# A change to a kernel

A Trainium2 kernel in Tile. Each change is traced through the code before it is run; then its result is given, and at the end why.

## The inputs

From the reference program:

~~~python
D_MODEL = 1024
BATCH = 1
SEQ = 256
DEPTH = 2
N_MIXERS = 4
GROUP_WIDTH = D_MODEL // N_MIXERS
HEAD_DIM = 64
N_HEADS = GROUP_WIDTH // HEAD_DIM
D_FF = ((8 * D_MODEL // 3 + 127) // 128) * 128
CONV_WIDTH = 3
CHUNK = 128
ROPE_BASE = 10000.0
RET_DECAY_EXP0 = 5
RWKV_W_RANK = 32
RWKV_A_RANK = 32
RWKV_G_RANK = 64
RWKV_COLS = 3 * GROUP_WIDTH + 2 * RWKV_W_RANK + 2 * RWKV_A_RANK + RWKV_G_RANK
MLSTM_COLS = 4 * GROUP_WIDTH + 4 * N_HEADS
P_TOTAL = 3 * GROUP_WIDTH + 4 * GROUP_WIDTH + RWKV_COLS + MLSTM_COLS
RMS_EPS = 1e-6
RWKV_GN_EPS = 64e-5
kernel_name = 'hybrid_parallel_mixer_encoder'
_first_inputs = setup_inputs
_narrow_inputs = setup_inputs
~~~

The reference program's inputs, by name, type and shape:

~~~text
x: float32 [1, 256, 1024]
norm_g: float32 [2, 6, 1024]
ffn_w_gate: float32 [2, 2, 1024, 2816]
ffn_w_up: float32 [2, 2, 1024, 2816]
ffn_w_down: float32 [2, 2, 2816, 1024]
w_in: float32 [2, 1024, 3792]
w_out: float32 [2, 1024, 1024]
conv_w: float32 [2, 3, 256]
conv_b: float32 [2, 256]
ret_decay_logit: float32 [2, 2, 4]
rwkv_mu: float32 [2, 960]
rwkv_w0: float32 [2, 2, 256]
rwkv_w2: float32 [2, 2, 32, 256]
rwkv_a0: float32 [2, 2, 256]
rwkv_a2: float32 [2, 2, 32, 256]
rwkv_g2: float32 [2, 64, 256]
rwkv_k_k: float32 [2, 256]
rwkv_k_a: float32 [2, 256]
rwkv_r_k: float32 [2, 4, 64]
rwkv_ln_w: float32 [2, 256]
rwkv_ln_b: float32 [2, 256]
mlstm_i_bias: float32 [2, 2, 4]
mlstm_f_bias: float32 [2, 2, 4]
mlstm_norm_w: float32 [2, 256]
~~~

## The kernel

This version passes the check below. Parts that the changes do not touch are left out, as marked.

~~~python
from contextlib import ExitStack, contextmanager, nullcontext
import numpy as np
import concourse.bass as bass
import concourse.tile as tile
from concourse import mybir
from concourse._compat import with_exitstack
F32 = mybir.dt.float32
F32R = mybir.dt.float32r
BF16 = mybir.dt.bfloat16
AF = mybir.ActivationFunctionType
ALU = mybir.AluOpType
AX = mybir.AxisListType
PSUM = bass.MemoryType.PSUM
P = 128
S = 256
D = 1024
DEPTH = 2
DFF = 2816
NFB = DFF // P
H = 4
HD = 64
L = 64
RMS_EPS = 1e-6
GN_EPS = 64e-5
EMH = 0.6065306597126334
_CSPEC = [
# ... lines 27 to 29 left out
_COFF = {}
# ... lines 31 to 34 left out
NCST = _o
# ... lines 36 to 59 left out
def _rel():
    d = np.arange(384)[None] - np.arange(P)[:, None] - 128
    return np.concatenate([np.maximum(d, 0), np.maximum(-d, 0)], 1).astype(np.float32)
_PSPEC = [
# ... lines 64 to 66 left out
_POFF = {}
# ... lines 68 to 71 left out
NPAR = _o
_Z = {"cb": 0, "cc": 256, "ch": 512, "rq": 768, "rk": 1024, "rv": 1280, "rg": 1536, "zw": 1792,
      "mq": 2752, "mk": 3008, "mv": 3264, "mo": 3520, "mi": 3776, "mf": 3784}
def _rng(a, n):
    return list(range(a, a + n))
def _blocks():
    zw = _Z["zw"]
    wl, al, gl = zw + 768, zw + 832, zw + 896
    b = [_rng(zw + 128 * i, 128) for i in range(6)]
    b.append(_rng(wl, 64) + _rng(al, 32) + _rng(_Z["mi"], 8) + [-1] * 24)
    b.append(_rng(gl, 64) + _rng(al + 32, 32) + _rng(_Z["mf"], 8) + [-1] * 24)
    return b
@with_exitstack
def tile_encoder(ctx: ExitStack, tc: tile.TileContext, x_in, wffn, win, wout, gains, params, idn, cst, rel, out, dbg=None):
    nc = tc.nc
    dbg = dbg or {}
    kp = ctx.enter_context(tc.tile_pool(name="kp", bufs=1))
    rawp = ctx.enter_context(tc.tile_pool(name="rawp", bufs=4))
    wp = ctx.enter_context(tc.tile_pool(name="wp", bufs=8))
    bigp = ctx.enter_context(tc.tile_pool(name="bigp", bufs=1))
    sp = ctx.enter_context(tc.tile_pool(name="sp", bufs=2))
    ps = ctx.enter_context(tc.tile_pool(name="ps", bufs=1, space=PSUM))
    PD, PA, PY = 2, 2, 3
    V, A, G, T = nc.vector, nc.scalar, nc.gpsimd, nc.tensor
    def tt(out, a, b, op, eng=V):
        eng.tensor_tensor(out=out, in0=a, in1=b, op=op)
    def mul(out, a, b, eng=V):
        tt(out, a, b, ALU.mult, eng)
    def add(out, a, b, eng=V):
        tt(out, a, b, ALU.add, eng)
    def sub(out, a, b, eng=V):
        tt(out, a, b, ALU.subtract, eng)
    def ts(out, a, s1, op0, s2=None, op1=None):
        if op1 is None:
            V.tensor_scalar(out=out, in0=a, scalar1=s1, scalar2=None, op0=op0)
        else:
            V.tensor_scalar(out=out, in0=a, scalar1=s1, scalar2=s2, op0=op0, op1=op1)
    def stt(out, a, s, b, op0, op1):
        V.scalar_tensor_tensor(out=out, in0=a, scalar=s, in1=b, op0=op0, op1=op1)
    def act(out, a, f, **kw):
        return A.activation(out, a, f, **kw)
    def red(out, a, op=ALU.add):
        V.tensor_reduce(out=out, in_=a, axis=AX.X, op=op)
    def f(a):
        return a.bitcast(F32)
    def k4(shape, dt=F32, name="k4"):
        return bigp.tile(shape, dt, tag="k4", bufs=13, name=name)
    def m4(shape, dt=F32, name="m4"):
        return bigp.tile(shape, dt, tag="m4", bufs=13, name=name)
    def w4(shape, dt=F32R, name="w4"):
        return wp.tile(shape, dt, tag="w4", name=name)
    def s2(name, shape=(P, 2, S), dt=F32):
        return sp.tile(list(shape), dt, tag="s2", bufs=6, name=name)
    def s1(name, shape=(P, S), dt=F32):
        return sp.tile(list(shape), dt, tag="s1", bufs=4, name=name)
    def a1(name, shape=(P, S), dt=F32):
        return sp.tile(list(shape), dt, tag="a1", bufs=3, name=name)
    def dump(name, ap):
        if name in dbg:
            nc.sync.dma_start(out=dbg[name], in_=ap)
    x = [[kp.tile([P, 512], F32, name=f"x{tk}{h}") for h in range(2)] for tk in range(2)]
    def load_x(tk, h):
        nc.sync.dma_start(out=x[tk][h], in_=x_in[tk * P:(tk + 1) * P, h * 512:(h + 1) * 512])
    ident = kp.tile([P, P], F32, name="ident")
    lg = kp.tile([P, DEPTH, 16], F32, name="lg")
    nhalf = kp.tile([P, 8], F32, name="nhalf")
    G.memset(nhalf, -0.5)
    misc = kp.tile([P, 3], F32, name="misc")
# ... lines 140 to 142 left out
    C = kp.tile([P, NCST], F32, name="C")
    pair = kp.tile([P, 8], F32R, name="pair")
    par, dv = {}, {}
    def c_(n):
        o, w = _COFF[n]
        return C[:, o:o + w]
    SB = [[kp.tile([P, 2, 2, L], F32, name=f"SB{d}{i}") for i in range(2)] for d in range(2)]
# ... lines 150 to 152 left out
    def p_(l, n):
        o, w = _POFF[n]
        return par[l][:, o:o + w]
    def load_small(l):
# ... lines 157 to 167 left out
        t = par[l] = sp.tile([P, NPAR], F32, tag="par", bufs=1, name=f"par{l}")
        nc.sync.dma_start(out=t, in_=params[l])
        t = dv[l] = sp.tile([P, 30], F32, tag="dv", bufs=2, name=f"dv{l}")
# ... lines 171 to 176 left out
    @contextmanager
    def held(*ins):
        with ExitStack() as c:
            for i in ins:
                c.enter_context(tc.issue_after(i.ins))
            yield
    class Stream:
        def __init__(self, dram, name, hold=None, first=False, order=None):
            self.hold, self.first, self.order = hold or {}, first, order
            self.dram, self.name, self.i, self.n = dram, name, 0, dram.shape[1] // 1024
            self.raw = None
        def next(self, pool=None):
            r = rawp.tile([P, 1024], F32, tag="raw", name=f"{self.name}raw{self.i}")
            n = 2 if self.first and self.i < 2 else 1
            for c in range(n):
                o, w = (self.order[self.i] if self.order else self.i) * 1024, 1024 // n
                self.dma = nc.sync.dma_start(out=r[:, c * w:(c + 1) * w], in_=self.dram[:, o + c * w:o + (c + 1) * w])
            if self.first and self.i == 1:
                load_x(1, 0)
                load_x(1, 1)
            new = pool or (w4, w4)
            hi = new[0]([P, 1024], F32R, name=f"{self.name}hi{self.i}")
            lo = new[1]([P, 1024], F32R, name=f"{self.name}lo{self.i}")
            n = 2 if self.i < SPLITC else 1
            with held(*self.hold.get(self.i, ())):
                for c in range(n):
                    cs = slice(c * 1024 // n, (c + 1) * 1024 // n)
                    act(hi[:, cs], r[:, cs], AF.Copy)
                    sub(lo[:, cs], r[:, cs], f(hi[:, cs]))
            self.i += 1
            return hi, lo
    TERMS = ((0, 0), (0, 1), (1, 0))
    def gain(l, i):
        t = k4([P, D], name=f"gain{l}_{i}")
        nc.scalar.dma_start(out=t, in_=gains[l, i:i + 1, :].broadcast_to([P, D]))
        return t
    def rstd(ms, n, name):
        r = sp.tile([P, 8], F32, tag="rstd", bufs=4, name=name)
        tt(r[:, 0:n], ms, nhalf[:, 0:n], ALU.pow, G)
        return r
    def new_xt(l, i):
        new = m4 if i == 2 else k4
        return [new([P, 2, 2, S], F32R, name=f"XT{l}_{i}{q}") for q in range(4)]
    def xt(XT, k, a):
        return XT[k // 2][:, k % 2, a, :]
    def xt2(XT, k):
        return XT[k // 2][:, k % 2, :, :]
    def norm_t(XT, g, tk, tag, hold=()):
        st = sp.tile([P, 3], F32, tag="st", bufs=4, name="st")
        xg = k4([P, D], name="xg")
        for h in range(2):
            hs = slice(h * 512, (h + 1) * 512)
            jk = sp.tile([P, 512], BF16, tag="jk", bufs=1, name="jk")
            with held(*hold):
                act(jk, x[tk][h], AF.Square, scale=1.0 / 32.0, accum_out=st[:, h:h + 1])
            if h == 1:
                stt(st[:, 2:3], st[:, 0:1], RMS_EPS, st[:, 1:2], ALU.add, ALU.add)
                r = rstd(st[:, 2:3], 1, "r_n")
            mul(xg[:, hs], x[tk][h], g[:, hs])
        scaled = V.tensor_scalar(out=xg[:, 0:512], in0=xg[:, 0:512], scalar1=r[:, 0:1], scalar2=None, op0=ALU.mult)
        scaled2 = act(xg[:, 512:1024], xg[:, 512:1024], AF.Copy, scale=r[:, 0:1])
        def turn():
            for q in range(2):
                part(q)
            return (scaled, scaled2), ends
        ends = []
        def part(q):
            pt = ps.tile([P, 4, P], F32, tag=tag, bufs={"d": PD, "a": PA, "y": PY}[tag], name="pt")
            for k in range(4):
                T.transpose(pt[:, k, :], xg[:, (q * 4 + k) * P:(q * 4 + k + 1) * P], ident)
            for j in range(2):
                t = XT[2 * q + j]
                hi, src = t[:, :, 0, tk * P:(tk + 1) * P], pt[:, 2 * j:2 * j + 2, :]
                ends[:] = (act(hi, src, AF.Copy),
                           V.tensor_tensor(out=t[:, :, 1, tk * P:(tk + 1) * P], in0=src, in1=f(hi), op=ALU.subtract))
        return turn
    def norm_first(XT, gT, tk, hold=()):
        st = sp.tile([P, 3], F32, tag="st", bufs=4, name="st")
        xs = k4([P, D], name="xs")
        for h in range(2):
            jk = sp.tile([P, 512], BF16, tag="jk", bufs=1, name="jk")
            with held(*hold):
                act(jk, x[tk][h], AF.Square, scale=1.0 / 32.0, accum_out=st[:, h:h + 1])
        stt(st[:, 2:3], st[:, 0:1], RMS_EPS, st[:, 1:2], ALU.add, ALU.add)
        r = rstd(st[:, 2:3], 1, "r_n")
        scaled = V.tensor_scalar(out=xs[:, 0:512], in0=x[tk][0], scalar1=r[:, 0:1], scalar2=None, op0=ALU.mult)
        act(xs[:, 512:1024], x[tk][1], AF.Copy, scale=r[:, 0:1])
        def turn():
            pts = [ps.tile([P, 4, P], F32, tag="y", bufs=PY, name="pt") for i in range(2)]
            for k in range(8):
                T.transpose(pts[k % 2][:, k // 2, :], xs[:, k * P:(k + 1) * P], ident)
            for k in range(8):
                hi, lo = (xt(XT, k, a)[:, tk * P:(tk + 1) * P] for a in range(2))
                src, gk = pts[k % 2][:, k // 2, :], gT[:, k:k + 1]
                ends[:] = (act(hi, src, AF.Copy, scale=gk),
                           V.scalar_tensor_tensor(out=lo, in0=src, scalar=gk, in1=f(hi), op0=ALU.mult, op1=ALU.subtract))
            return (scaled,), ends
        ends = []
        return turn
    def resid(g, yt, tk, half, store):
        c = 2.0 if half else 1.0
        st = sp.tile([P, 3], F32, tag="st3", bufs=4, name="st3")
        for h in range(2):
            jk = sp.tile([P, 512], BF16, tag="jk", bufs=1, name="jk")
            act(jk, yt[h], AF.Square, scale=c / 32.0, accum_out=st[:, h:h + 1])
        yg = k4([P, D], name="yg")
        mul(yg[:, 0:512], yt[0], g[:, 0:512])
        stt(st[:, 2:3], st[:, 0:1], c * c * RMS_EPS, st[:, 1:2], ALU.add, ALU.add)
        r = rstd(st[:, 2:3], 1, "r_y")
        mul(yg[:, 512:1024], yt[1], g[:, 512:1024])
        for i, c in enumerate((slice(0, 512), slice(512, 768), slice(768, 1024)) if store else (slice(0, 512), slice(512, 1024))):
            xs = x[tk][c.start // 512][:, c.start % 512:c.start % 512 + c.stop - c.start]
            stt(xs, yg[:, c], r[:, 0:1], xs, ALU.mult, ALU.add)
            if store:
                (nc.scalar if i == 1 else nc.sync).dma_start(out=out[tk * P:(tk + 1) * P, c], in_=xs)
    def ytiles(name):
        return [[ps.tile([P, 512], F32, tag="a" if a and b and PY < 4 else "y", bufs=PA if a and b and PY < 4 else PY, name=f"{name}_{a}{b}") for b in range(2)] for a in range(2)]
    def rowgemm(yt, hT, wd, tk, first, last):
        for i, (a, b) in enumerate(TERMS):
            for h in range(2):
                T.matmul(yt[h], lhsT=hT[:, a, tk * P:(tk + 1) * P], rhs=wd[b][:, h * 512:(h + 1) * 512],
                         start=first and i == 0, stop=last and i == 2)
    def colgemm_y(dst, w, XT, hold=None):
        n = 0
        for k in range(8):
            for a, b in TERMS:
                with tc.issue_after(hold.ins) if hold and n == 0 else nullcontext():
                    T.matmul(dst, lhsT=w[a][:, k * P:(k + 1) * P], rhs=xt(XT, k, b), start=n == 0, stop=n == 23)
                n += 1
            if k % KD == KD - 1:
                yield 0.32 * KD
    TA, TB, TC, SG = 4, 2, 5, 2
    NPRO, NEPI, SPLITC, WARM, W_FIN, ZW = 3, 7, 4, 6, 6.0, 2
    RATIO, RATIO2, W_PREP, W_INV, GRAIN, R1, R2, WQ, QG, KD = 0.8, 0.6, 8, 12, 0.8, 1.4, 1.2, 0.12, 8, 2
    def ffn(hold, l, j, XT, before2, ahead, after, first, last, mix_next):
        st = Stream(wffn[l, j], f"f{l}{j}_", hold, first)
        ws, hts, nb = {}, {}, [0]
        def fetch_ab(fb):
            new = (m4, m4) if fb == 2 or (fb == 1 and hold is None) else None
            ws[fb] = [st.next(new), st.next(new)]
        def fetch_d(fb):
            n = fb - (NFB - NEPI)
            new = (k4, m4)
            if n >= 0 and not last:
                if mix_next:
                    new = (m4, m4) if n < 4 else (k4, m4) if n == 4 else (k4, k4)
                else:
                    new = (k4, m4) if n < 3 else (m4, m4)
            ws[fb].append(st.next(new))
        def new_ht(fb):
            if fb >= NFB - 3:
                hts[fb] = sp.tile([P, 2, S], F32R, tag="d2", bufs=3, name="hT")
            else:
                hts[fb] = s2("hT", dt=F32R)
        def half_block(fb, tk, inside=None):
            wa, wb = ws[fb][:2]
            pg = ps.tile([P, 2, P], F32, tag="d", bufs=PD, name="pgh")
# ... lines 334 to 346 left out
        def half_fin(fb, tk, h):
            ph = ps.tile([P, P], F32, tag="o", bufs=1, name="ph")
            T.transpose(ph, h, ident)
            hT = hts[fb]
            act(hT[:, 0, tk * P:(tk + 1) * P], ph, AF.Copy)
            sub(hT[:, 1, tk * P:(tk + 1) * P], ph, f(hT[:, 0, tk * P:(tk + 1) * P]))
        def block(fb, inside=None):
            wa, wb = ws[fb][:2]
            gu = []
            for u in range(2):
                tag = "ddo"[nb[0] % 3]
                nb[0] += 1
                pg = ps.tile([P, 2, S], F32, tag=tag, bufs={"d": PD, "o": 1}[tag], name="pg")
# ... lines 360 to 380 left out
        def rows(fbs, tk):
            for h in range(2):
                for fb in fbs:
                    for i, (a, b) in enumerate(TERMS):
                        ins = T.matmul(y[tk][h], lhsT=hts[fb][:, a, tk * P:(tk + 1) * P], rhs=ws[fb][2][b][:, h * 512:(h + 1) * 512],
                                       start=fb == 0 and i == 0, stop=fb == NFB - 1 and i == 2)
            return ins
        halves = 2 if first else NPRO
        turn = None
        hh = []
        for fb in range(NPRO):
# ... lines 392 to 400 left out
        for fb in range(NPRO):
# ... lines 402 to 429 left out
        for fb in range(fb0, NFB - 4):
# ... lines 431 to 442 left out
        for fb in range(NFB - 3, NFB):
# ... lines 444 to 447 left out
        for fb in range(NFB - 4, NFB - 1):
            rows([fb], 0)
        end0 = rows([NFB - 1], 0)
        turn = after(0, y[0])
        with held(end0):
            for n, fb in enumerate(range(NFB - NEPI, NFB - SG)):
                rows([fb], 1)
                if n == TA and turn:
                    turn()
            rows(range(NFB - SG, NFB), 1)
        return y, {2: done[1:], 3: done[1:]}, mid
    def split_out(dst, src_ps):
        act(dst[:, 0], src_ps, AF.Copy)
        sub(dst[:, 1], src_ps, f(dst[:, 0]))
    def mixers(hold, l, XT, before2, ahead, after):
        st = Stream(win[l], f"i{l}_", hold, order=_rng(0, 14) + _rng(16, 8) + _rng(14, 2) + _rng(24, 6))
        D_ = dv[l]
        PR = lambda n: p_(l, n)
        def vg(before2):
            pv = [ps.tile([P, 512], F32, tag="d", bufs=PD, name=f"pvg{i}") for i in range(2)]
            ws = [st.next() for j in range(4)]
            turn = before2()
            for n in range(16):
                tk, k = divmod(n, 8)
                if n == 8:
                    turn()
                w = ws[k // 2]
                for i, (a, b) in enumerate(TERMS):
                    T.matmul(pv[tk], lhsT=xt(XT, k, a)[:, tk * P:(tk + 1) * P],
                             rhs=w[b][:, (k % 2) * 512:(k % 2 + 1) * 512], start=k == 0 and i == 0, stop=k == 7 and i == 2)
            return pv
        def vg_y():
            pv = [ps.tile([P, 512], F32, tag="d", bufs=PD, name=f"pvh{i}") for i in range(2)]
            pvh.extend(pv)
            for j in range(4):
                w = st.next()
                for tk in range(2):
                    for k in (2 * j, 2 * j + 1):
                        for i, (a, b) in enumerate(TERMS):
                            T.matmul(pv[tk], lhsT=xt(XT, k, a)[:, tk * P:(tk + 1) * P],
                                     rhs=w[b][:, (k % 2) * 512:(k % 2 + 1) * 512], start=k == 0 and i == 0, stop=k == 7 and i == 2)
                        yield 0.64
        pvh = []
        pv = vg(before2)
        v1 = sp.tile([P, 2, H, HD + 1], F32, tag="v1", bufs=1, name="v1")
        G.memset(v1[:, :, :, HD:HD + 1], 1.0)
        og = sp.tile([P, 2, 256], F32, tag="og", bufs=1, name="og")
        for tk in range(2):
# ... lines 496 to 498 left out
        yT = [None] * 4
        def new_yt(m):
            yT[m] = (k4 if m == 2 else m4)([P, 2, 2, S], F32R, name=f"yT{l}_{m}")
        zs2 = [k4([P, 4, S], name=f"zs{i}") for i in range(2)]
        z_last = []
        def zblock(b, w=None):
            for t in zblock_y(b, w):
                pass
        def zblock_y(b, w=None):
            zb = zs2[b // 4][:, b % 4, :]
            pz = ps.tile([P, 512], F32, tag="d", bufs=PD, name="pz")
            yield from colgemm_y(pz[:, 0:S], w or st.next(), XT)
            z_act = act(zb, pz[:, 0:S], AF.Copy, scale=D_[:, b:b + 1])
            for o, i in ((slice(1, S), slice(0, S - 1)), (slice(0, S - 1), slice(1, S))):
                z_stt = V.scalar_tensor_tensor(out=zb[:, o], in0=pz[:, i], scalar=D_[:, 8 + b:9 + b], in1=zb[:, o],
                                               op0=ALU.mult, op1=ALU.add)
            z_last[:] = z_act, z_stt
# ... lines 516 to 519 left out
        def headsum(dst, a):
            for tk in range(2):
                for p in range(2):
                    T.matmul(dst[:, tk, 2 * p:2 * p + 2], lhsT=a[:, p, tk * P:(tk + 1) * P], rhs=c_("bd")[:, 0:65:64],
                             start=tk == 0 and p == 0, stop=True, skip_group_check=True)
        def headspread(dst, r):
            for p in range(2):
                for tk in range(2):
                    for h in range(2):
                        T.matmul(dst[half[h], p, tk * P:(tk + 1) * P], lhsT=r[:, tk, 2 * p + h:2 * p + h + 1].broadcast_to([P, 64]),
                                 rhs=ident, start=p == 0 and tk == 0, stop=True, skip_group_check=True)
# ... lines 531 to 536 left out
        Fw, gT, Mrow, mi, lf = gA[:, 0], gA[:, 1, 0], gB[:, 0:2], gB[:, 2], gB[:, 3]
# ... lines 538 to 546 left out
        def some(n):
            for i in range(n):
                next(z0, None)
        for d in range(2):
            pw = ps.tile([P, 2, S], F32, tag="y", bufs=PY, name="pw")
            pa = ps.tile([P, 2, S], F32, tag="y", bufs=PY, name="pa")
# ... lines 553 to 559 left out
            if d == 0:
                pn = ps.tile([P, 2, 4], F32, tag="y", bufs=PY, name="pn")
                headsum(pn, sq)
                rk = sp.tile([P, 2, 4], F32, tag="rk", bufs=1, name="rk")
                ts(rk, pn, 1048576.0, ALU.mult, 1048576e-24, ALU.max)
                tt(rk, rk, nhalf.rearrange("p (a b) -> p a b", a=2), ALU.pow, G)
            for p in range(2):
                dst = lwt[:, 2 * d + p, :] if d == 0 else lwt[:, 2 * d + p, ::-1]
                act(dst, pw[:, p, :], AF.Tanh, scale=0.5, bias=D_[:, 16 + 2 * d + p:17 + 2 * d + p])
            for p in range(2):
                act(tha[:, 2 * d + p, :], pa[:, p, :], AF.Tanh, scale=0.5, bias=D_[:, 20 + 2 * d + p:21 + 2 * d + p])
        sgl = s1("sgl")
        act(sgl[0:64], zg[0:64, 1, :], AF.Tanh, scale=0.5)
# ... lines 573 to 587 left out
        prk = ps.tile([P, 2, S], F32, tag="y", bufs=PY, name="prk")
# ... lines 589 to 600 left out
        PL = sp.tile([P, 16], F32, tag="PL", bufs=1, name="PL")
        GP = [[None, None], [None, None]]
        gmask = c_("gmask").rearrange("p (o c) -> p o c", o=1).broadcast_to([P, 8, L])
        for d in range(2):
            E4 = E1.rearrange("p (a n) t -> p a n t", a=4)[:, 2 * d:2 * d + 2]
            ar4 = ar[d].rearrange("p (a n) s t -> p a n s t", a=2)
            def tv(a):
                v = a if d == 0 else a[:, ::-1]
                return v.rearrange("p (n t) -> p n t", t=L)
            for p in range(2):
                dp = 2 * d + p
                ee = e2[:, dp, :].rearrange("p (n t) -> p n t", t=L)
                act(kd[:, dp, :], tha[:, dp, :], AF.Identity, scale=D_[:, 24 + p:25 + p], bias=D_[:, 26 + p:27 + p])
                stt(tha[:, dp, :], tha[:, dp, :], 1.0, kk[:, p, :], ALU.add, ALU.mult)
                mul(bk[d][:, p, :, p, :], ee, tv(tha[:, dp, :]))
# ... lines 616 to 620 left out
        V.tensor_copy(out=PL, in_=E1[:, :, L - 1])
        def finish(o_, gate, m, scale=None):
            sq_ = m4([P, 2, S], name="sq_")
            act(sq_, o_, AF.Square, scale=0.125)
            ms = sp.tile([P, 8], F32, tag="ms8", bufs=2, name="ms8")
            red(ms, sq_.rearrange("p a (h v) -> p (a h) v", v=HD))
            ts(ms, ms, RMS_EPS, ALU.add)
            r = rstd(ms, 8, "r8")
            mul(gate, gate, o_)
            g4 = gate.rearrange("p a (h v) -> p (a h) v", v=HD)
            mul(g4, g4, r.rearrange("p (h o) -> p h o", o=1).broadcast_to([P, 8, HD]))
            yield W_FIN
            pt = ps.tile([P, 2, S], F32, tag="a", bufs=PA, name="ptf")
            for c in range(2):
                for tk in range(2):
                    T.transpose(pt[:, c, tk * P:(tk + 1) * P], gate[:, tk, c * P:(c + 1) * P], ident)
            new_yt(m)
            if scale is None:
                split_out(yT[m], pt)
            else:
                for c in range(2):
                    act(yT[m][:, 0, c, :], pt[:, c, :], AF.Copy, scale=scale[:, c:c + 1])
                    stt(yT[m][:, 1, c, :], pt[:, c, :], scale[:, c:c + 1], f(yT[m][:, 0, c, :]), ALU.mult, ALU.subtract)
        hold = {}
        def rwkv():
            yield W_PREP
            for d in range(2):
                for p in range(2):
                    GP[d][p] = k4([P, 8, 2, L], name=f"GP{d}{p}")
                    pgs = [ps.tile([P, 4, P], F32, tag="y", bufs=PY, name=f"pgr{h}") for h in range(2)]
# ... lines 651 to 662 left out
            UV = [k4([P, 2, 4, 2, L], name=f"UV{d}") for d in range(2)]
            bkT = [k4([P, 2, 4, P], name=f"bkT{d}") for d in range(2)]
            akv = k4([P, 2, 4, 2, L], name="akv")
            for d in range(2):
                vv = zv if d == 0 else vr
                pv_ = ps.tile([P, 2, 2, P], F32, tag="y", bufs=PY, name="pv")
# ... lines 669 to 675 left out
                for p in range(2):
                    pk = ps.tile([P, 4, P], F32, tag="y", bufs=PY, name="pk")
# ... lines 678 to 694 left out
            pb = ps.tile([P, 2, S], F32, tag="y", bufs=PY, name="pb")
# ... lines 696 to 699 left out
            pgt = ps.tile([P, 2, S], F32, tag="y", bufs=PY, name="pgt")
# ... lines 701 to 709 left out
            SI = s2("SI", (P, 16, 2, 16))
# ... lines 711 to 719 left out
            SO = s2("SO", (P, 16, 2, 16))
# ... lines 721 to 725 left out
            X = s1("X16", (P, 16, 16))
# ... lines 727 to 740 left out
            G8 = sp.tile([P, 8, 8], F32, tag="G8", bufs=1, name="G8")
            t8 = s2("t8", (P, 8, 8, 8))
            def prod8(dst, a, b):
                mul(t8, a.rearrange("p t (o u) -> p t o u", o=1).broadcast_to([P, 8, 8, 8]),
                    b.rearrange("p u (o j) -> p o j u", o=1).broadcast_to([P, 8, 8, 8]))
                red(dst, t8)
            prod8(G8, A16[:, 8:16, 0:8], Xd[0])
            prod8(X[:, 8:16, 0:8], Xd[1], G8)
            def spread(name, src):
                Xf = s2("Xf", (P, 16, 2, 16))
                mul(Xf, src.rearrange("p t (o u) -> p t o u", o=1).broadcast_to([P, 16, 2, 16]),
                    c_("m01").rearrange("p (o b e) -> p o b e", o=1, e=1).broadcast_to([P, 16, 2, 16]))
                Xs = s2("Xs", (P, 16, 2, 16))
                V.transpose(out=Xs.rearrange("p a b c -> p (a b c)"), in_=Xf.rearrange("p a b c -> p (a b c)"))
                dst = sp.tile([P, 16, 32], F32, tag="d2", bufs=3, name=name)
                A.copy(dst.rearrange("p s (b t) -> p t b s", b=2), Xs)
                return dst
            Dn = spread("Dn", X.rearrange("p a b -> p b a"))
            DT = spread("DT", X)
            def quads():
                for d in range(2):
                    for i in range(8):
                        for q in range(4):
                            yield d, i, q, slice(32 * q, 32 * q + 32), 8 * d + i
            En = sp.tile([P, 16, 32], F32, tag="d2", bufs=3, name="En")
            pe = ps.tile([P, 16, 32], F32, tag="y", bufs=PY, name="pe")
# ... lines 767 to 778 left out
            pf = ps.tile([P, 16, 32], F32, tag="y", bufs=PY, name="pe3")
# ... lines 780 to 784 left out
            pe = ps.tile([P, 16, 32], F32, tag="y", bufs=PY, name="pe2")
# ... lines 786 to 798 left out
            F_ = sp.tile([P, 16, 32], F32, tag="d2", bufs=3, name="F_")
            pe = ps.tile([P, 16, 32], F32, tag="y", bufs=PY, name="pe4")
            pf = ps.tile([P, 16, 32], F32, tag="y", bufs=PY, name="pe5")
# ... lines 802 to 821 left out
            for d in range(2):
                pv_ = ps.tile([P, 4, 2, L], F32, tag="y", bufs=PY, name="pakv")
# ... lines 824 to 831 left out
            oT = ps.tile([P, 2, S], F32, tag="o", bufs=1, name="oT")
            S0 = [None, None]
            for n in range(4):
                for d in range(2):
                    i0 = 8 * d
                    W = akv[:, d, n]
                    if n:
                        pw = ps.tile([P, 2, L], F32, tag="y", bufs=PY, name="pwc")
# ... lines 840 to 843 left out
                        Wn = sp.tile([P, 2, L], F32, tag="W", bufs=2, name="W")
                        add(Wn, pw, W)
                        W = Wn
                    if n < 3:
                        psn = ps.tile([P, 2, 2, L], F32, tag="y", bufs=PY, name="psn")
# ... lines 849 to 854 left out
                    pu = ps.tile([P, 2, L], F32, tag="y", bufs=PY, name="pu")
# ... lines 856 to 889 left out
            pm = ps.tile([P, 2, S], F32, tag="y", bufs=PY, name="pm")
# ... lines 891 to 897 left out
            pv2 = ps.tile([P, 2, 4], F32, tag="y", bufs=PY, name="pv2")
            headsum(pv2, sq2)
            rs = sp.tile([P, 2, 4], F32, tag="rs", bufs=1, name="rs")
# ... lines 901 to 903 left out
            prs = ps.tile([P, 2, S], F32, tag="y", bufs=PY, name="prs")
# ... lines 905 to 912 left out
        cc = sp.tile([P, 2, 8], F32, tag="cc", bufs=1, name="cc")
        em = sp.tile([P, 2, 8], F32, tag="em", bufs=1, name="em")
        rv, rg = rvg[:, 0], rvg[:, 1]
        def scores(t, sk, name):
            pq = [ps.tile([P, 2, S], F32, tag="a", bufs=PA, name=f"{name}{hp}") for hp in range(2)]
            for p in range(2):
                for hp in range(2):
                    T.matmul(pq[hp][:, p, :], lhsT=t[half[hp], 2 + p, sk * P:(sk + 1) * P], rhs=t[half[hp], p, :],
                             start=p == 0, stop=True, skip_group_check=True)
            yield 0.86
            return pq
        def rev_(d):
            return (lambda a: a) if d == 0 else (lambda a: a[:, ::-1])
        def gate_scan(d, after):
            with held(after):
                if d == 0:
                    act(lf[r8], lf[r8], AF.Ln, bias=1.0)
                    stt(lf[r8], xf[r8], 0.0, lf[r8], ALU.min, ALU.subtract)
                rev, Fr, cr = rev_(d), Fw[r8, d, :], gT[32 * d:32 * d + 8, :]
                V.tensor_tensor_scan(out=rev(Fr), data0=ones1[r8].broadcast_to([8, S]), data1=rev(lf[r8]), initial=0.0,
                                     op0=ALU.mult, op1=ALU.add)
                sub(cr, mi[r8], Fr)
                V.tensor_tensor_scan(out=rev(Mrow[r8, d, :]), data0=rev(cr), data1=rev(cr), initial=0.0,
                                     op0=ALU.max, op1=ALU.max)
        def gate_sums():
            MR = s2("MR", dt=F32R)
            G.memset(f(MR[64:128]), 0.0)
            for d in range(2):
                act(MR[r8, d, :], Mrow[r8, d, :], AF.Copy)
            for d in range(2):
                sub(MR[64:72, d, :], Mrow[r8, d, :], f(MR[r8, d, :]))
                add(gT[64 + 32 * d:72 + 32 * d, :], Fw[r8, d, :], Mrow[r8, d, :])
            return MR
        def mq_in(bs):
            for b in bs:
                pz = ps.tile([P, 512], F32, tag="d", bufs=PD, name="pz")
                yield from colgemm_y(pz[:, 0:S], qw[b] if b < 2 else st.next(), XT)
                act(mq[:, b, :], pz[:, 0:S], AF.Copy)
        def z_in():
            for i in range(2):
                yield from zblock_y(4 + i, zw[i])
            hold["zv"] = True
        def ret_in():
            for b in range(4):
                pz = ps.tile([P, 512], F32, tag="d", bufs=PD, name="pz")
                yield from colgemm_y(pz[:, 0:S], st.next(), XT)
                zc = sp.tile([P, S], F32, tag="sh", bufs=2, name="zc")
                for i in range(4):
                    act(zc[32 * i:32 * i + 32], pz[32 * (i ^ 1):32 * (i ^ 1) + 32, 0:S], AF.Copy)
                mul(rq[:, b, :], pz[:, 0:S], c_("cos"))
                mul(zc, zc, c_("sin"))
                add(rq[:, b, :], rq[:, b, :], zc)
        def ret_v():
            yield from vg_y()
            pv = pvh
            for tk in range(2):
                act(rv[:, tk, :], pv[tk][:, 0:256], AF.Copy)
                act(rg[:, tk, :], pv[tk][:, 256:512], AF.Tanh, scale=0.5)
                ts(rg[:, tk, :], rg[:, tk, :], 0.5, ALU.mult, 0.5, ALU.add)
                mul(rg[:, tk, :], rg[:, tk, :], pv[tk][:, 256:512])
        def mlstm():
            while "MR" not in hold:
                yield 0.3
            MR = hold["MR"]
# ... lines 977 to 980 left out
            for d in range(2):
                for hp in range(2):
                    pm_ = ps.tile([P, 2, S], F32, tag="a", bufs=PA, name="pmb")
# ... lines 984 to 988 left out
                    if d == 0 and hp == 0:
                        pc = ps.tile([P, 2, 16], F32, tag="o", bufs=1, name="pc")
# ... lines 991 to 1016 left out
            for tk in range(2):
                for d in range(2):
                    po = ps.tile([P, H, HD + 1], F32, tag="a", bufs=PA, name="pom")
# ... lines 1020 to 1027 left out
                    dn = sp.tile([P, H], F32, tag="dn", bufs=4, name="dn")
# ... lines 1029 to 1032 left out
                    if d == 0:
                        mul(hsum[:, tk], po[:, :, 0:HD], db)
                    else:
                        ob = a1("ob", (P, H, HD))
                        mul(ob, po[:, :, 0:HD], db)
                        add(hsum[:, tk], hsum[:, tk], ob)
            yield from finish(hsum.rearrange("p a h v -> p a (h v)"), og, 3, PR("mn"))
            if l == 0:
                dump("y3", yT[3].bitcast(F32))
        sds = []
        def ret():
            dec = [m4([P, 2, 384], name=f"dec{hp}") for hp in range(2)]
            with held(z_last[1]):
                for h in range(H):
                    dt_ = dec[h % 2][:, h // 2, :]
                    ts(dt_, rl[:, 0, :], lg[:, l, h:h + 1], ALU.mult)
                    stt(dt_, rl[:, 1, :], lg[:, l, 4 + h:5 + h], dt_, ALU.mult, ALU.add)
            for hp in range(2):
                act(dec[hp], dec[hp], AF.Exp)
            sd = [m4([P, H, S], name=f"sd{sk}") for sk in range(2)]
            yield 0.6
            for sk in range(2):
                psr = yield from scores(rq, sk, "psr")
                for hp in range(2):
                    ps_ = psr[hp]
                    sv = sd[sk].rearrange("p (a b) t -> p a b t", b=2)[:, :, hp, :]
                    stt(sv, ps_, 0.125, dec[hp][:, :, P - sk * P:P - sk * P + S], ALU.mult, ALU.mult)
            sds.extend(sd)
        def ret_o():
            sd = sds
            por = ps.tile([P, 2, H, HD], F32, tag="a", bufs=PA, name="por")
            for tk in range(2):
                for h in range(H):
                    for sk in range(2):
                        for c in range(2):
                            T.matmul(por[half[c], tk, h, :], lhsT=sd[sk][:, h, tk * P + 64 * c:tk * P + 64 * c + 64],
                                     rhs=rv[:, sk, h * HD:(h + 1) * HD],
                                     start=(tk == 0 and h == 0 and sk == 0), stop=sk == 1, skip_group_check=True)
                    yield 0.34
            yield from finish(por.rearrange("p a h v -> p a (h v)"), rg, 1)
            if l == 0:
                dump("y1", yT[1].bitcast(F32))
        def conv():
            cwp = PR("cw")
            new_yt(0)
            for b in range(2):
                zc = []
                for n in ("cb", "cc"):
                    pz = ps.tile([P, 512], F32, tag="d", bufs=PD, name="pz")
                    yield from colgemm_y(pz[:, 0:S], st.next(), XT, hold["q"])
                    t = a1(n)
                    act(t, pz[:, 0:S], AF.Copy)
                    zc.append(t)
                pz = ps.tile([P, 512], F32, tag="d", bufs=PD, name="pz")
                yield from colgemm_y(pz[:, 0:S], st.next(), XT, hold["q"])
                up = sp.tile([P, S + 2], F32, tag="zp", bufs=2, name="up")
                G.memset(up[:, 0:1], 0.0)
                G.memset(up[:, S + 1:S + 2], 0.0)
                mul(up[:, 1:S + 1], pz[:, 0:S], zc[1])
                yc = sp.tile([P, S], F32, tag="sh", bufs=2, name="yc")
                ts(yc, up[:, 1:S + 1], cwp[:, 3 * b + 1:3 * b + 2], ALU.mult, PR("cb")[:, b:b + 1], ALU.add)
                stt(yc, up[:, 0:S], cwp[:, 3 * b:3 * b + 1], yc, ALU.mult, ALU.add)
                stt(yc, up[:, 2:S + 2], cwp[:, 3 * b + 2:3 * b + 3], yc, ALU.mult, ALU.add)
                mul(yc, yc, zc[0])
                split_out(yT[0][:, :, b, :], yc)
            if l == 0:
                dump("y0", yT[0].bitcast(F32))
        def mix(a, b, ratio):
            ta = tb = 0.0
            for w in a:
                going = False
                ta += w
                yield w
                while ratio * ta - tb >= GRAIN or (going and tb < ratio * ta):
                    going = True
                    t = next(b, None)
                    if t is None:
                        tb = 1e9
                    else:
                        tb += t
                        yield t
            yield from b
        def seq_(*gs):
            for g in gs:
                yield from g
        def until(last, g):
            for w in g:
                yield w
                if w == last:
                    return
        ro = ret_o()
        fill1 = seq_(mq_in((0, 1)), z_in(), ret_in(), mix(ret(), ret_v(), R1), mix(until(W_FIN, ro), mq_in((2, 3)), R1))
        so = Stream(wout[l], f"o{l}_", order=[2, 3, 4, 5, 0, 1, 6, 7])
        y = [[ps.tile([P, 512], F32, tag=t, bufs=b, name=f"ym{l}_{a}{h}") for h in range(2)]
             for a, (t, b) in enumerate((("d", PD), ("a", PA)))]
        wo = []
        def project():
            for i in range(6):
                wo.append(so.next((w4, w4) if i < 2 else (m4, m4)))
                rowgemm(y[0], yT[(1, 0, 3)[i // 2]][:, :, i % 2, :], wo[i], 0, i == 0, False)
                yield 0.64
            wo.extend([so.next((m4, m4)), so.next((w4, w4))])
        fill2 = seq_(mix(seq_((1.0 for i in range(1)), ro, mlstm()), conv(), R2), project())
        tm = tf = 0.0
        rest, ratio = fill1, RATIO
        for w in rwkv():
            if w == "gains":
                for step in range(3):
                    ahead(step)
                continue
            if w == "zv":
                while "zv" not in hold:
                    tf += next(rest)
                continue
# ... lines 1147 to 1152 left out
            if ratio * tm - tf >= GRAIN:
                while tf < ratio * tm:
                    t = next(rest, None)
                    tf = 1e9 if t is None else tf + t
        for t in rest:
            pass
        def wo_rows(i, tk, h):
            for n, (a, b) in enumerate(TERMS):
                T.matmul(y[tk][h], lhsT=yT[(1, 0, 3, 2)[i // 2]][:, a, i % 2, tk * P:(tk + 1) * P],
                         rhs=wo[i][b][:, h * 512:(h + 1) * 512], start=tk == 1 and i == 0 and n == 0, stop=i == 7 and n == 2)
        for tk, i in ((0, 6), (1, 0), (1, 1), (1, 2), (0, 7)):
            for h in range(2):
                wo_rows(i, tk, h)
        turn = after(0, y[0])
        for h in range(2):
            wo_rows(3, 1, h)
        for h in range(2):
            for i in range(4, 8):
                wo_rows(i, 1, h)
                if h == 0 and i == TC:
                    turn()
# ... lines 1174 to 1178 left out
    XT = new_xt(0, 0)
    g8, gT = s1("g8", (8, P)), sp.tile([P, 8], F32, tag="rstd", bufs=4, name="gT")
# ... lines 1181 to 1185 left out
    pq = ps.tile([P, 256], F32, tag="o", bufs=1, name="pq")
    z = SB[0][0].rearrange("p a b c -> p (a b c)")
    for i in range(WARM):
        T.matmul(pq, lhsT=z[:, 0:P], rhs=z, start=True, stop=True)
        if i == WARM - 2:
            pgT = ps.tile([P, 8], F32, tag="a", bufs=PA, name="pgT")
            T.transpose(pgT, g8, ident[0:8, 0:8])
            act(gT, pgT, AF.Copy)
    done = norm_first(XT, gT, 0)()
    pend = lambda: norm_first(XT0, gT, 1, done[1])
    XT0, done = XT, {0: done[0], 1: done[1]}
    for n, (kind, l, j) in enumerate(seq):
        i = gi[(kind, j)]
        half = kind == "f"
        nxt = seq[n + 1] if n + 1 < len(seq) else None
        box = {}
        def ahead(step, l=l, i=i, nxt=nxt, box=box):
            if step == 0:
                box["g"] = gain(l, i + 1)
            elif step == 1 and nxt:
                box["gn"] = gain(nxt[1], gi[(nxt[0], nxt[2])])
            elif nxt:
                box["XT"] = new_xt(nxt[1], gi[(nxt[0], nxt[2])])
        def after(tk, yt, half=half, nxt=nxt, box=box):
            resid(box["g"], yt, tk, half, nxt is None)
            if nxt:
                return norm_t(box["XT"], box["gn"], tk, "a" if tk else "d" if half else "y")
        if kind == "f":
            y, done, mid = ffn(done, l, j, XT, pend, ahead, after, n == 0, nxt is None, nxt is not None and nxt[0] == "m")
        else:
            y, done = mixers(done, l, XT, pend, ahead, after)
        if kind == "f" and j == 0:
            with held(*mid):
                load_small(l)
        if nxt:
            pend = lambda after=after, y=y: after(1, y[1])
            XT = box["XT"]
        else:
# ... lines 1224 to 1234 left out
    def colb(ix):
        return wz[:, :, ix].reshape(DEPTH, 8, P, P).transpose(0, 2, 1, 3).reshape(DEPTH, P, 1024)
    def rowb(c0):
        return w[:, :, c0:c0 + 512].reshape(DEPTH, 8, P, 512).transpose(0, 2, 1, 3).reshape(DEPTH, P, 4096)
# ... lines 1239 to 1243 left out
    win = np.ascontiguousarray(np.concatenate(pcs, -1))
    wo = f("w_out").reshape(DEPTH, 8, P, D)[:, [6, 7, 2, 3, 0, 1, 4, 5]]
    wout = np.ascontiguousarray(wo.transpose(0, 2, 1, 3)).reshape(DEPTH, P, 8 * D)
    par = np.zeros((DEPTH, P, NPAR), np.float32)
    def put(n, a, r0=0):
        o, wd = _POFF[n]
        par[:, r0:r0 + a.shape[1], o:o + wd] = a
    def chan(a):
        return np.moveaxis(a.reshape(DEPTH, -1, P), 1, 2)
# ... lines 1253 to 1275 left out
_ORDER = ["x", "wffn", "win", "wout", "gains", "params", "idn", "cst", "rel"]
def kernel(**inputs):
# ... lines 1278 to 1282 left out
    for name in _ORDER:
        a = np.ascontiguousarray(lay[name])
        arrays[f"in_{name}_dram"] = a
        args.append(nc.dram_tensor(f"in_{name}_dram", a.shape, mybir.dt.from_np(a.dtype), kind="ExternalInput").ap())
    o = nc.dram_tensor("out_0_dram", (S, D), F32, kind="ExternalOutput").ap()
# ... lines 1288 to 1292 left out
~~~

## The check

Each version is built for the chip and then run in the instruction-level simulator with its race detector on. The run must end, and the outputs must be finite and agree with the reference within bounds. A version can fail by a data race, a semaphore race, a deadlock, NaN or inf, wrong values, a read of memory that it has not written, or a refusal by the build. The simulator fills memory that was never written with NaN and refuses most reads of bytes that still belong to an earlier tile. Tile gives a tile its slot at its first write; tiles of one tag take their slots in the order in which the code first writes them, while other ready work may be reordered; a deadlock over slots is found when the kernel is built. The race detector takes semaphore waits and drains, with what follows from them, as order. Queue order serves between TensorE's matmuls and transposes, except in the row-tile case below; on another engine it does not order a compute instruction's write after an earlier compute instruction's read, whatever the distance. It also counts as data races, when nothing orders them, two engines on one PSUM bank and 32-partition quadrant, reads included; two matmuls from different row tiles of one tiling mode into one bank and quadrant; and two Pool instructions in which different Q7 cores both read or both write the same 16 partitions, the cores being counted from each operand's start partition. A wait on an engine's compute instruction covers its earlier compute instructions. Most reads of SBUF or PSUM bytes last written under another tensor's name are refused, padding included.

## Change 1, to the kernel above

~~~diff
--- before.py
+++ after.py
@@ -198,11 +198,12 @@
             hi = new[0]([P, 1024], F32R, name=f"{self.name}hi{self.i}")
             lo = new[1]([P, 1024], F32R, name=f"{self.name}lo{self.i}")
             n = 2 if self.i < SPLITC else 1
+            self.halves = []
             with held(*self.hold.get(self.i, ())):
                 for c in range(n):
                     cs = slice(c * 1024 // n, (c + 1) * 1024 // n)
-                    act(hi[:, cs], r[:, cs], AF.Copy)
-                    sub(lo[:, cs], r[:, cs], f(hi[:, cs]))
+                    self.halves.append((act(hi[:, cs], r[:, cs], AF.Copy),
+                                        V.tensor_tensor(out=lo[:, cs], in0=r[:, cs], in1=f(hi[:, cs]), op=ALU.subtract)))
             self.i += 1
             return hi, lo
     TERMS = ((0, 0), (0, 1), (1, 0))
@@ -261,17 +262,20 @@
         r = rstd(st[:, 2:3], 1, "r_n")
         scaled = V.tensor_scalar(out=xs[:, 0:512], in0=x[tk][0], scalar1=r[:, 0:1], scalar2=None, op0=ALU.mult)
         act(xs[:, 512:1024], x[tk][1], AF.Copy, scale=r[:, 0:1])
-        def turn():
+        def turn(halfway=None):
             pts = [ps.tile([P, 4, P], F32, tag="y", bufs=PY, name="pt") for i in range(2)]
             for k in range(8):
                 T.transpose(pts[k % 2][:, k // 2, :], xs[:, k * P:(k + 1) * P], ident)
             for k in range(8):
                 hi, lo = (xt(XT, k, a)[:, tk * P:(tk + 1) * P] for a in range(2))
                 src, gk = pts[k % 2][:, k // 2, :], gT[:, k:k + 1]
-                ends[:] = (act(hi, src, AF.Copy, scale=gk),
+                with held(*(halfway(tuple(ends)) if halfway and k == 4 else ())):
+                    e_ = act(hi, src, AF.Copy, scale=gk)
+                ends[:] = (e_,
                            V.scalar_tensor_tensor(out=lo, in0=src, scalar=gk, in1=f(hi), op0=ALU.mult, op1=ALU.subtract))
-            return (scaled,), ends
+            return ()
         ends = []
+        turn.ends, turn.scaled = ends, scaled
         return turn
     def resid(g, yt, tk, half, store):
         c = 2.0 if half else 1.0
@@ -305,15 +309,25 @@
                 n += 1
             if k % KD == KD - 1:
                 yield 0.32 * KD
-    TA, TB, TC, SG = 4, 2, 5, 2
+    TA, TB, TC, SG = 4, 2, 7, 2
     NPRO, NEPI, SPLITC, WARM, W_FIN, ZW = 3, 7, 4, 6, 6.0, 2
     RATIO, RATIO2, W_PREP, W_INV, GRAIN, R1, R2, WQ, QG, KD = 0.8, 0.6, 8, 12, 0.8, 1.4, 1.2, 0.12, 8, 2
-    def ffn(hold, l, j, XT, before2, ahead, after, first, last, mix_next):
+    def ffn(hold, l, j, XT, before1, before2, ahead, after, first, last, mix_next):
         st = Stream(wffn[l, j], f"f{l}{j}_", hold, first)
         ws, hts, nb = {}, {}, [0]
         def fetch_ab(fb):
-            new = (m4, m4) if fb == 2 or (fb == 1 and hold is None) else None
-            ws[fb] = [st.next(new), st.next(new)]
+            m = (m4, m4)
+            new = m if fb == 2 or (fb == 1 and hold is None) else None
+            ws[fb] = [st.next(new)]
+            def second(ends=None):
+                if ends:
+                    st.hold[1] = ends
+                ws[fb].append(st.next(new))
+                return st.halves[0]
+            if before1 and fb == 0:
+                before1(second)
+            else:
+                second()
         def fetch_d(fb):
             n = fb - (NFB - NEPI)
             new = (k4, m4)
@@ -455,12 +469,12 @@
                 if n == TA and turn:
                     turn()
             rows(range(NFB - SG, NFB), 1)
-        return y, {2: done[1:], 3: done[1:]}, mid
+        return y, {i: done[1:] for i in range(2 if mix_next else 1, 4)}, mid
     def split_out(dst, src_ps):
         act(dst[:, 0], src_ps, AF.Copy)
         sub(dst[:, 1], src_ps, f(dst[:, 0]))
     def mixers(hold, l, XT, before2, ahead, after):
-        st = Stream(win[l], f"i{l}_", hold, order=_rng(0, 14) + _rng(16, 8) + _rng(14, 2) + _rng(24, 6))
+        st = Stream(win[l], f"i{l}_", hold, order=_rng(0, 14) + _rng(16, 4) + _rng(14, 2) + _rng(20, 10))
         D_ = dv[l]
         PR = lambda n: p_(l, n)
         def vg(before2):
@@ -557,7 +571,7 @@
                 T.matmul(pa[:, p, :], lhsT=aw[64:96, p * P:(p + 1) * P], rhs=zg[64:96, d, :],
                          start=p == 0, stop=True, skip_group_check=True)
             some(2 * ZW)
-            if d == 0:
+            if d == 1:
                 pn = ps.tile([P, 2, 4], F32, tag="y", bufs=PY, name="pn")
                 headsum(pn, sq)
                 rk = sp.tile([P, 2, 4], F32, tag="rk", bufs=1, name="rk")
@@ -619,7 +633,7 @@
                 mul(kd[:, dp, :], kd[:, dp, :], zk[:, p, :])
                 mul(bk[d][:, p, :, 1 - p, :], ee, tv(kd[:, dp, :]))
         V.tensor_copy(out=PL, in_=E1[:, :, L - 1])
-        def finish(o_, gate, m, scale=None):
+        def finish(o_, gate, m, scale=None, tag="a"):
             sq_ = m4([P, 2, S], name="sq_")
             act(sq_, o_, AF.Square, scale=0.125)
             ms = sp.tile([P, 8], F32, tag="ms8", bufs=2, name="ms8")
@@ -630,7 +644,7 @@
             g4 = gate.rearrange("p a (h v) -> p (a h) v", v=HD)
             mul(g4, g4, r.rearrange("p (h o) -> p h o", o=1).broadcast_to([P, 8, HD]))
             yield W_FIN
-            pt = ps.tile([P, 2, S], F32, tag="a", bufs=PA, name="ptf")
+            pt = ps.tile([P, 2, S], F32, tag=tag, bufs={"a": PA, "o": 1}[tag], name="ptf")
             for c in range(2):
                 for tk in range(2):
                     T.transpose(pt[:, c, tk * P:(tk + 1) * P], gate[:, tk, c * P:(c + 1) * P], ident)
@@ -1036,7 +1050,7 @@
                         ob = a1("ob", (P, H, HD))
                         mul(ob, po[:, :, 0:HD], db)
                         add(hsum[:, tk], hsum[:, tk], ob)
-            yield from finish(hsum.rearrange("p a h v -> p a (h v)"), og, 3, PR("mn"))
+            yield from finish(hsum.rearrange("p a h v -> p a (h v)"), og, 3, PR("mn"), "o")
             if l == 0:
                 dump("y3", yT[3].bitcast(F32))
         sds = []
@@ -1121,17 +1135,24 @@
                 if w == last:
                     return
         ro = ret_o()
-        fill1 = seq_(mq_in((0, 1)), z_in(), ret_in(), mix(ret(), ret_v(), R1), mix(until(W_FIN, ro), mq_in((2, 3)), R1))
+        fill1 = seq_(mq_in((0, 1)), z_in(), ret_in(), mq_in((2, 3)), mix(ret(), ret_v(), R1), until(W_FIN, ro))
         so = Stream(wout[l], f"o{l}_", order=[2, 3, 4, 5, 0, 1, 6, 7])
-        y = [[ps.tile([P, 512], F32, tag=t, bufs=b, name=f"ym{l}_{a}{h}") for h in range(2)]
-             for a, (t, b) in enumerate((("d", PD), ("a", PA)))]
+        y = [[], []]
         wo = []
+        def wo_rows(i, tk, h):
+            for n, (a, b) in enumerate(TERMS):
+                T.matmul(y[tk][h], lhsT=yT[(1, 0, 3, 2)[i // 2]][:, a, i % 2, tk * P:(tk + 1) * P],
+                         rhs=wo[i][b][:, h * 512:(h + 1) * 512], start=i == 0 and n == 0, stop=i == 7 and n == 2)
         def project():
-            for i in range(6):
-                wo.append(so.next((w4, w4) if i < 2 else (m4, m4)))
-                rowgemm(y[0], yT[(1, 0, 3)[i // 2]][:, :, i % 2, :], wo[i], 0, i == 0, False)
+            for i in range(8):
+                wo.append(so.next((w4, w4) if i < 2 or i == 7 else (m4, m4)))
+            for i, tk in ((0, 0), (1, 0), (2, 0), (3, 0), (0, 1), (1, 1), (4, 0), (5, 0)):
+                if not y[tk]:
+                    t, b = (("d", PD), ("a", PA))[tk]
+                    y[tk][:] = [ps.tile([P, 512], F32, tag=t, bufs=b, name=f"ym{l}_{tk}{h}") for h in range(2)]
+                for h in range(2):
+                    wo_rows(i, tk, h)
                 yield 0.64
-            wo.extend([so.next((m4, m4)), so.next((w4, w4))])
         fill2 = seq_(mix(seq_((1.0 for i in range(1)), ro, mlstm()), conv(), R2), project())
         tm = tf = 0.0
         rest, ratio = fill1, RATIO
@@ -1156,21 +1177,19 @@
                     tf = 1e9 if t is None else tf + t
         for t in rest:
             pass
-        def wo_rows(i, tk, h):
-            for n, (a, b) in enumerate(TERMS):
-                T.matmul(y[tk][h], lhsT=yT[(1, 0, 3, 2)[i // 2]][:, a, i % 2, tk * P:(tk + 1) * P],
-                         rhs=wo[i][b][:, h * 512:(h + 1) * 512], start=tk == 1 and i == 0 and n == 0, stop=i == 7 and n == 2)
-        for tk, i in ((0, 6), (1, 0), (1, 1), (1, 2), (0, 7)):
+        for tk, i in ((0, 6), (1, 2), (0, 7)):
             for h in range(2):
                 wo_rows(i, tk, h)
         turn = after(0, y[0])
         for h in range(2):
             wo_rows(3, 1, h)
+        for i in (4, 5):
+            for h in range(2):
+                wo_rows(i, 1, h)
+        turn()
         for h in range(2):
-            for i in range(4, 8):
+            for i in (6, 7):
                 wo_rows(i, 1, h)
-                if h == 0 and i == TC:
-                    turn()
         return y, None
     seq = []
     for l in range(DEPTH):
@@ -1191,9 +1210,9 @@
             pgT = ps.tile([P, 8], F32, tag="a", bufs=PA, name="pgT")
             T.transpose(pgT, g8, ident[0:8, 0:8])
             act(gT, pgT, AF.Copy)
-    done = norm_first(XT, gT, 0)()
-    pend = lambda: norm_first(XT0, gT, 1, done[1])
-    XT0, done = XT, {0: done[0], 1: done[1]}
+    turn0 = norm_first(XT, gT, 0)
+    pend = lambda: norm_first(XT0, gT, 1, turn0.ends)
+    XT0, done = XT, {0: (turn0.scaled,)}
     for n, (kind, l, j) in enumerate(seq):
         i = gi[(kind, j)]
         half = kind == "f"
@@ -1211,7 +1230,7 @@
             if nxt:
                 return norm_t(box["XT"], box["gn"], tk, "a" if tk else "d" if half else "y")
         if kind == "f":
-            y, done, mid = ffn(done, l, j, XT, pend, ahead, after, n == 0, nxt is None, nxt is not None and nxt[0] == "m")
+            y, done, mid = ffn(done, l, j, XT, turn0 if n == 0 else None, pend, ahead, after, n == 0, nxt is None, nxt is not None and nxt[0] == "m")
         else:
             y, done = mixers(done, l, XT, pend, ahead, after)
         if kind == "f" and j == 0:
~~~

### Trace

1. The diff in order.
- `Stream.next`: records `(act, sub)` pairs in `self.halves`. Operands are unchanged.
- `norm_first.turn`: takes `halfway`, called at k == 4. It returns `()`, and `ends`/`scaled` become attributes.
- `TC` 5 → 7. `ffn` takes `before1`, and `fetch_ab` fetches its second weight through `second`.
- `ffn` return: hold keys 1..3 when the next stage is an ffn, 2..3 when it is a mixer.
- `win` order: chunks 14, 15 move before 20..23.
- `headsum(pn, sq)` and `rk` move from d == 0 to d == 1 (PSUM tag "y").
- `finish` gets a tag; the mlstm one puts `ptf` on "o".
- `fill1`: `mq_in((2, 3))` runs before `ret`/`ret_v`, and `until` is no longer mixed.
- `y` tiles are made inside `project`, which fetches 8 weights first and adds two `y[1]` products.
- `wo_rows` moves up, and the tail products are reordered around `turn()`.
- Top level: `turn0` is passed as `before1`, and `done` is `{0: (scaled,)}`.

2. `halves`. The former `sub` helper called `tt`, which called `V.tensor_tensor` with the same `out`, `in0`, `in1`, `op`. For i = 1, `SPLITC` = 4 gives n = 2 and two pairs. `second` returns `st.halves[0]` directly after its own `st.next`, so the list belongs to that chunk. Same arithmetic, no new bytes.

3. First ffn, by hand. `fetch_ab(0)`: `st.next` fetches chunk 0, with its split held after `scaled` (VectorE only). Then `before1(second)` is `turn0(second)`: two "y" tiles, eight transposes of `xs`, then k = 0..3 write hi/lo of `XT`. At k = 4 `ends` holds the k = 3 pair, so `tuple(ends)` is nonempty. `second` sets `st.hold[1]`, fetches chunk 1 held behind that pair, and returns the first half's pair. Only `e_` at k = 4 is held behind it.
   Do the edges form a ring? They run k = 3 pair → chunk 1 halves → `e_`(4). Chunk 1's split reads only its raw tile, and its slots come from w4 with 8 buffers (chunk 0 uses two, chunk 1 two). Nothing there needs k ≥ 4, so there is no ring.

4. Is `st.hold` a usable dict? `hold` is `{0: (turn0.scaled,)}`, which is truthy, so `self.hold` is that dict and key 1 is added before `next` reads it. `self.i` is 1 there, so `load_x(1, 0)` and `load_x(1, 1)` are still issued.

5. `pend` calls `norm_first(XT0, gT, 1, turn0.ends)`. An empty list would only mean no hold. `XT` data stay ordered by Tile's own tracking: the matmuls of fb 0 read bytes that `turn0` writes. Where `before2()` and its `turn()` are called lies in left-out lines of `ffn`, and so does whatever takes the now empty `()`. That is not guessed at; an empty tuple still slices.

6. Hold keys 1..3. `done[1:]` was already used as a value for keys 2 and 3, so its elements are already accepted by `held`. The added key 1 places a chunk's split behind instructions traced in the earlier ffn. An edge towards older instructions cannot close a ring unless those wait on the newer chunk, and they precede it in every tag order.

7. `win` order against consumption. List: 0..13, 16..19, 14, 15, 20..29. `vg` takes four chunks (0..3), then come the z blocks and the `qw`/`zw` prefetch, through 13. `ret_in` takes four: 16, 17, 18, 19. `mq_in((2, 3))` takes two: 14, 15, since `qw[b] if b < 2 else st.next()`. `ret_v` takes four: 20..23. `conv` takes six: 24..29. Before, 16..23 fed `ret_in` and `ret_v`, then 14, 15 fed `mq_in`. Every consumer gets the same data. Total 14 + 4 + 2 + 10 = 30.

8. "d" slots in the new `fill1`. `vg_y` takes both "d" banks for `pvh` while mixed with `ret`, which takes only tag "a" (`psr`). `mq_in((2, 3))` has finished its `pz` by then, so no `pz` is wanted while `pvh` is half done.

9. `pn` at d == 1. "y" has 3 banks: pw0 → bank 0, pa0 → 1, pw1 → 2, pa1 → 0 after pw0's Tanh reads, pn → 1 after pa0's Tanh reads. These releases come from instructions traced earlier. `rk` is written before `prk`'s section; the printed lines between contain no reader of it inside the loop.

10. `ptf` on "o" with one bank. Other users of the tag: `oT` in `rwkv`, `pc` in `mlstm`. Could `ptf` be stuck behind `oT`, whose last readers may be traced after it? Those readers belong to `rwkv`, whose printed PSUM tiles after `oT` are all "y", and `yT[2]` goes to k4. Fill tiles dependent on `ptf` are `yT[3]` and wo (m4, w4) and `y` (d, a). No printed rwkv tile stands behind those, so the scheduler can run the rwkv work first and `oT` frees its bank. `pc` is made once, at d == 0 and hp == 0, well ahead of `finish`; its readers are in left-out `mlstm` lines.

11. `project` slots. w4: i = 0, 1, 7 give 6 of 8. m4: i = 2..6 give 10, plus `yT[0]`, `yT[1]`, `yT[3]` makes 13 of 13. Is 13 reachable? `XT`, `dec`, `sd` and `sq_`, among the other m4 tiles, must be released: `XT` by `conv`'s last `colgemm_y`, `sd` by `ret_o`, `sq_` by its `red`; all are traced before `project`. The same 13 were held by the old code once i = 6 was fetched; only the time of the fetch moves. No release depends on a product of `project`.

12. Banks for `y`. `y[0]` takes both "d" banks after all `pz`. `y[1]` takes both "a" banks at (0, 1), the fifth product. Later "a" users: with mlstm's `ptf` moved to "o", the last "a" tiles before are `pom`, released by the `mul`s into `hsum`/`ob`. The next "a" request is `norm_t` for tk = 1, after `resid` has read `y[1]`. This closes.

13. Accumulation. `y[0]`: 0, 1, 2, 3, 4, 5 in `project`, then 6, 7. `y[1]`: 0, 1 in `project`, then 2, 3, (4, 5), (6, 7). `start` holds only at i == 0, n == 0, and `stop` at i == 7, n == 2. Each `y[tk][h]` is a [128, 512] fp32 tile, a whole bank, so one group's start cannot clear another's bits, which the Trainium skill describes as cleared over a bank and its quadrants. Each index occurs once.

14. Are the operands ready? i = 0, 1 read `yT[1]` (by `ro`), 2, 3 `yT[0]` (by `conv`), 4, 5 `yT[3]` (by `mlstm`): all traced before `project`. 6, 7 read `yT[2]`, after the rwkv loop. `for t in rest` drains `project`, so `y[0]` holds two tiles before `after(0, y[0])`. `turn()` uses the "y" tag, which rwkv has left.

15. Weighing. Data, indices and accumulation agree on every traced path. The riskiest new access is `ptf` on the single "o" bank, closed by step 10: `oT`'s release does not depend on `ptf`. What remains is unseen use in `ffn` of the `()` return, and any rwkv m4 tile in left-out lines. The forecast is that the version passes.

Verdict before the run: it passes the check (chance of passing: 77 in 100).

### Result

The version passed the check.

## Why change 1 passed

A near version read memory that it had not written, or went out of bounds:

~~~text
RuntimeError: Attempt to read data for psum tensor ym0_10_2451 (id: 79) accessed memory that's potentially conflicting with
  - pom_3893 (line 1033, id: 158)
~~~

From that version to this one:

~~~diff
--- before.py
+++ after.py
@@ -1138,6 +1138,5 @@
         fill1 = seq_(mq_in((0, 1)), z_in(), ret_in(), mq_in((2, 3)), mix(ret(), ret_v(), R1), until(W_FIN, ro))
         so = Stream(wout[l], f"o{l}_", order=[2, 3, 4, 5, 0, 1, 6, 7])
-        y = [[ps.tile([P, 512], F32, tag=t, bufs=b, name=f"ym{l}_{a}{h}") for h in range(2)]
-             for a, (t, b) in enumerate((("d", PD), ("a", PA)))]
+        y = [[], []]
         wo = []
         def wo_rows(i, tk, h):
@@ -1149,24 +1148,10 @@
                 wo.append(so.next((w4, w4) if i < 2 or i == 7 else (m4, m4)))
             for i, tk in ((0, 0), (1, 0), (2, 0), (3, 0), (0, 1), (1, 1), (4, 0), (5, 0)):
+                if not y[tk]:
+                    t, b = (("d", PD), ("a", PA))[tk]
+                    y[tk][:] = [ps.tile([P, 512], F32, tag=t, bufs=b, name=f"ym{l}_{tk}{h}") for h in range(2)]
                 for h in range(2):
                     wo_rows(i, tk, h)
                 yield 0.64
-        def until(last, g):
-            for w in g:
-                yield w
-                if w == last:
-                    return
-        ro = ret_o()
-        fill1 = seq_(mq_in((0, 1)), z_in(), ret_in(), mq_in((2, 3)), mix(ret(), ret_v(), R1), until(W_FIN, ro))
-        so = Stream(wout[l], f"o{l}_", order=[2, 3, 4, 5, 0, 1, 6, 7])
-        y = [[ps.tile([P, 512], F32, tag=t, bufs=b, name=f"ym{l}_{a}{h}") for h in range(2)]
-             for a, (t, b) in enumerate((("d", PD), ("a", PA)))]
-        wo = []
-        def project():
-            for i in range(6):
-                wo.append(so.next((w4, w4) if i < 2 else (m4, m4)))
-                rowgemm(y[0], yT[(1, 0, 3)[i // 2]][:, :, i % 2, :], wo[i], 0, i == 0, False)
-                yield 0.64
-            wo.extend([so.next((m4, m4)), so.next((w4, w4))])
         fill2 = seq_(mix(seq_((1.0 for i in range(1)), ro, mlstm()), conv(), R2), project())
         tm = tf = 0.0
~~~

The easiest place to break is the start of the `y[1]` group. `wo_rows` opens a group only where `start=i == 0 and n == 0`, and the tail begins `y[1]` at `wo_rows(2, 1, h)`. So `y[1]` must get its i = 0 product earlier. The pairs `(0, 1), (1, 1)` in `project` supply it; the tail then adds 2 to 7.

The near version also had those pairs, but a second `def project()` below them replaced that function. It issues only `rowgemm(y[0], ...)`. The i = 0 and 1 products of `y[1]` were never issued, so its first matmul was i = 2 without `start`. The rule comes from the PSUM skill page: a matmul without the first flag adds where the written bit is set. Here that is likely the bank of a finished `pom`, also tag "a". The message fits: a read for `ym0_10`, that is `y[1][0]`, conflicting with `pom_3893`; it names no instruction.

Removing the stale copy restores the start. Creating `y` up front is not the fault: the kernel before the change did so too, protected by `(1, 0)` in its tail loop and `start=tk == 1 and i == 0 and n == 0`.

On a chip. No chip run of this version is shown, and a pass in the simulator leaves that open.

The trace in hindsight. The forecast was right. Step 13 decided it: it counts `y[1]` as "0, 1 in `project`, then 2, 3, (4, 5), (6, 7)" with `start` only at i == 0, which is exactly what the near version lacked. Step 15 names another access as riskiest, though the near run failed at the group start. Recounted: 10 plus 3 m4 tiles make 13 of 13, w4 takes 6 of 8, and (0, 1) is the fifth product; all hold. Step 10's list of users of the "o" tag is incomplete: `ph` and `pg` in `ffn` and the warm-up `pq` take it too, but outside the mixer stage, so its conclusion stands. Step 14 assumes that the left-out lines switch `rest` to `fill2`; steps 5, 10 and 11 also leave doubts on lines not printed. The pass settles these.

To carry over. When matmuls of one accumulation group are moved between a helper and a tail, list for each output every product in issue order, and check that the definition that is actually in force issues the one with `start` first.
